# A change to a kernel

A Trainium2 kernel in Tile. Each change is traced through the code before it is run; then its result is given, and at the end why.

## The inputs

From the reference program:

~~~python
D_MODEL = 1024
BATCH = 1
SEQ = 1024
DEPTH = 2
N_MIXERS = 2
N_META = 16
Q_BLOCK = 128
META_PAD = Q_BLOCK - N_META
EPS = 1e-6
NEG_BIG = -1e30
CONV_EXPAND = 2
CONV_WIDTH = CONV_EXPAND * D_MODEL
CONV_KERNEL = 31
CONV_IN = 3 * CONV_WIDTH
DIFF_HEADS = 8
DIFF_HEAD_DIM = D_MODEL // DIFF_HEADS // 2
DIFF_V_DIM = 2 * DIFF_HEAD_DIM
DIFF_QK_WIDTH = 2 * DIFF_HEADS * DIFF_HEAD_DIM
DIFF_WIDTH = DIFF_HEADS * DIFF_V_DIM
DIFF_IN = 2 * DIFF_QK_WIDTH + 2 * DIFF_WIDTH
N_CONV_LAYERS = (DEPTH + 1) // 2
N_ATTN_LAYERS = DEPTH // 2
kernel_name = "interleaved_conformer_conv_diff_attention_trunk"
_drawn_inputs = setup_inputs
def setup_inputs(seed: int = 0) -> dict:
    key = jax.random.key(seed)
    ks = jax.random.split(key, 20)
    f32 = jnp.float32
    nrm = lambda k, shape, s: jax.random.normal(k, shape, f32) * s
    return {
        "x": nrm(ks[0], (BATCH, SEQ, D_MODEL), 1.0),
        "meta_tokens": nrm(ks[1], (N_META, D_MODEL), 1.0),
        "norm_gain": 1.0 + nrm(ks[2], (DEPTH, D_MODEL), 0.02),
        "final_norm_gain": 1.0 + nrm(ks[3], (D_MODEL,), 0.02),
        "conv_w_in": nrm(ks[4], (N_CONV_LAYERS, D_MODEL, CONV_IN), D_MODEL ** -0.5),
        "conv_dw_kernel": nrm(ks[5], (N_CONV_LAYERS, CONV_KERNEL, CONV_WIDTH), CONV_KERNEL ** -0.5),
        "conv_dw_bias": nrm(ks[6], (N_CONV_LAYERS, CONV_WIDTH), 0.01),
        "conv_ln_gain": 1.0 + nrm(ks[7], (N_CONV_LAYERS, CONV_WIDTH), 0.02),
        "conv_ln_bias": nrm(ks[8], (N_CONV_LAYERS, CONV_WIDTH), 0.01),
        "conv_w_out": nrm(ks[9], (N_CONV_LAYERS, CONV_WIDTH, D_MODEL), CONV_WIDTH ** -0.5),
        "attn_w_in": nrm(ks[10], (N_ATTN_LAYERS, D_MODEL, DIFF_IN), D_MODEL ** -0.5),
        "attn_lambda_q1": nrm(ks[11], (N_ATTN_LAYERS, DIFF_HEAD_DIM), 0.1),
        "attn_lambda_k1": nrm(ks[12], (N_ATTN_LAYERS, DIFF_HEAD_DIM), 0.1),
        "attn_lambda_q2": nrm(ks[13], (N_ATTN_LAYERS, DIFF_HEAD_DIM), 0.1),
        "attn_lambda_k2": nrm(ks[14], (N_ATTN_LAYERS, DIFF_HEAD_DIM), 0.1),
        "attn_subln_gain": 1.0 + nrm(ks[15], (N_ATTN_LAYERS, DIFF_V_DIM), 0.02),
        "attn_w_out": nrm(ks[16], (N_ATTN_LAYERS, DIFF_WIDTH, D_MODEL), DIFF_WIDTH ** -0.5),
    }
def setup_inputs(seed=0):
    import zlib
    import numpy as np
    out = dict(_drawn_inputs(seed))
    spreads = {}
    factors = {'norm_gain': 3.007,
     'final_norm_gain': 3.0,
     'conv_dw_bias': 7.074,
     'conv_ln_gain': 5.862,
     'conv_ln_bias': 8.0,
     'attn_lambda_k1': 2.695,
     'attn_lambda_q2': 2.694,
     'attn_lambda_k2': 4.03,
     'attn_subln_gain': 8.0}
    for name, (base, spread) in spreads.items():
        noise = np.random.default_rng([zlib.crc32(name.encode()), seed]).standard_normal(out[name].shape)
        drawn = base * np.exp(spread * noise) if base else spread * noise
        out[name] = __import__('jax').numpy.asarray(drawn.astype(out[name].dtype))
    for name, factor in factors.items():
        out[name] = (out[name] * factor).astype(out[name].dtype)
    return out
~~~

## The kernel

This version passes the check below. Parts that the changes do not touch are left out, as marked.

~~~python
import math
from contextlib import ExitStack
from itertools import zip_longest
import numpy as np
import concourse.bass as bass
import concourse.tile as tile
from concourse import mybir
from concourse._compat import with_exitstack
from concourse.masks import make_identity
F32 = mybir.dt.float32
F32R = mybir.dt.float32r
AF = mybir.ActivationFunctionType
ALU = mybir.AluOpType
PSUM = bass.MemoryType.PSUM
DRAM = bass.MemoryType.DRAM
P = 128
D = 1024
SEQ = 1024
META = 16
T = SEQ + META
KD = D // P
CW = 2048
CT = CW // P
TAPS = 31
HEADS = 8
HD = 64
EPS = 1e-6
LAMBDA_INIT = 0.8 - 0.6 * math.exp(-0.3 * 1)
BIG = 1e30
CH = [(0, 348), (348, 346), (694, 346)]
BANK = [(0, 512), (512, 512), (1024, 16)]
EV = (TAPS + 1) // 2
HT = T // 2
PAD = (TAPS - 1) // 2
POOL_C = 4
ZPAT = "0101010101010000"
AHEAD = 1
TLS = True
VR = 2
NSC = 3
WENG = "GGG"
KL = "G"
YL = "V"
WP = 800
HP = 500
ZP = 0
PSC = ()
LOOK = 5
YM = (5, 7, 11, 13, 15, 19, 23)
SE = "V"
NPART = 7
WARM = 8
WARM_P = 0
SQE = "AVAVAVAV_AAAAAAAA_AAAAAAAA"
SUE = "VPVPVPVP_GGGGGGGG_VGVGVGVG"
LOV = [(0, 2, 4, 6)] * 3
SR = "G"
SOE = "V"
SOH = 4
AGATE = [(7, 0)] * 3 + [(7, 1)] * 4
AQ = "GGGGGGG"
DIR0 = (False, False, False)
DIR1 = True
LOU = "VGVVVGVV_VVVVVVVG_VVVVVVVG"
GE = ("GV", "VG")
WL = "GG"
SP_R = 200
ORDER = "u0_t0_p0_u1_t1_p1_u2_t2_p2_s0_s1_s2"
FC = [(512, 256), (768, 256)]
HXM = 6
WB = 2
NP = 100
FWENG = "GV"
TAHEAD = 1
NORM0 = 1
NORM_D = 0
OUT0 = [(), (), (0,), (1, 5), (2,), (3, 6), (4,), (7,)]
POOL_0 = 3
LASTW = "GGVVVVVV"
POOL_F = 3
CWE = "VVVV"
FADD = "GVGVGVGV"
CP = 0
ZDQ = 1
STW = (3 * CT + 2,)
LNZ = 13
LN1 = 3
GREL = (6, 7)
LG = (1, 4, 7, 10, 13)
LAG = 3
RE = "GGGGGGGG"
RP = [(3, 0), (2, 0), (3, 1), (2, 1), (3, 2), (2, 2), (3, 3), (2, 3)]
OK = [(range(8), ())] * 2 + [(range(4), range(4, 8), (), ())] * 5
PRODUCTS = [
    (("+10", "+11"), ("+00",), ("+10", "-11")),
    (("+00", "+01"), ("+11",), ("-00", "+01")),
    (("+00",), ("+01", "-11"), ("+01", "+11")),
    (("+11",), ("+10", "-00"), ("+00", "+10")),
    (("+00", "+11"), ("+00", "+11"), ("+00", "+11")),
    (("+10", "-00"), ("+00", "+01"), ("+11",)),
    (("+01", "-11"), ("+10", "+11"), ("+00",)),
]
@with_exitstack
def trunk(
    ctx: ExitStack,
    tc: tile.TileContext,
    xt: bass.AP,
    xn: bass.AP,
    conv_in: bass.AP,
    conv_out: bass.AP,
    attn_in: bass.AP,
    attn_out: bass.AP,
# ... lines 113 to 118 left out
):
    nc = tc.nc
    V, A, G, PE, SP = nc.vector, nc.scalar, nc.gpsimd, nc.tensor, nc.sync
    gp = ctx.enter_context(tc.tile_pool(name="gp", bufs=1))
    dr = ctx.enter_context(tc.tile_pool(name="dr", bufs=1, space=DRAM))
    psg = ctx.enter_context(tc.tile_pool(name="pj", bufs=1, space=PSUM))
    def hn(name, shape=(P, 2, T), dt=F32R, last=False):
        return gp.tile(list(shape), dt, tag="hx" if last else "hn", name=name, bufs=1 if last else 7)
    def stage(n, name, dt=F32):
        return gp.tile([P, T], dt, tag=f"st{n % 2}", name=name, bufs=1)
    def proj(name):
        return psg.tile([P, 512], F32, tag="proj", name=name, bufs=2)
    def trans(name):
        return psg.tile([P, 512], F32, tag="trans", name=name, bufs=2)
    turn = [0]
    def mm(name):
        turn[0] += 1
        return (proj if turn[0] % 2 else trans)(name)
    scratch = []
    def small(name, w, bufs=4):
        return scratch[-1].tile([P, w], F32, tag="sm", name=name, bufs=bufs)
    ones = gp.tile([P, P], F32, name="ones")
    V.memset(ones, 1.0)
    ident = gp.tile([P, P], F32, name="ident")
    make_identity(nc, ident)
    zero = gp.tile([P, 1], F32, name="zero")
    V.memset(zero, 0.0)
    eps = gp.tile([P, 1], F32, name="eps")
    V.memset(eps, EPS)
    mod = gp.tile([P, KD, 3], F32, name="mod")
    sub_g = gp.tile([P, 1], F32, name="sub_g")
    def lo_part(eng, out_, full, hi):
        return eng.tensor_tensor(out=out_, in0=full, in1=hi, op=ALU.subtract)
    class Weights:
        def __init__(self, order, ahead, staged):
            self.staged, self.kept = staged, {}
            self.order, self.ahead, self.done, self.ready = order, ahead, 0, []
        def prepare(self):
            if self.done == len(self.order):
                return
            n = self.done
            src, eng, *rest = self.order[n]
            self.done += 1
            wf = gp.tile([P, KD, P], F32, tag="wf", name=f"wf{n}", bufs=2)
            SP.dma_start(out=wf, in_=src)
            if rest:
                for q in range(2):
                    ks = slice(4 * q, 4 * q + 4)
                    t = small(f"wo{n}_{q}", w=512).rearrange("p (k c) -> p k c", c=P)
                    SP.dma_start(out=t, in_=rest[0][:, ks])
                    WADD.tensor_tensor(out=wf[:, ks], in0=wf[:, ks], in1=t, op=rest[1])
            if n < 2:
                for q in range(2):
                    ks = slice(4 * q, 4 * q + 4)
                    (V if GE[n][q] == "V" else G).tensor_tensor(
                        out=wf[:, ks], in0=wf[:, ks], in1=mod[:, ks, 0:1].to_broadcast([P, 4, P]), op=ALU.mult
                    )
            keep = self.kept.get(n - len(self.order))
            if keep:
                wh, wl = keep()
            elif n in self.staged:
                wh, wl = stage(0, f"wh{n}", F32R), scratch[-1].tile([P, T], F32R, tag="vr", name=f"wl{n}", bufs=VR)
                wh, wl = [t[:, :D].rearrange("p (k c) -> p k c", c=P) for t in (wh, wl)]
            else:
                wh = gp.tile([P, KD, P], F32R, tag="wh", name=f"wh{n}", bufs=WB)
                wl = gp.tile([P, KD, P], F32R, tag="wl", name=f"wl{n}", bufs=WB)
            A.activation(out=wh, in_=wf, func=AF.Copy)
            lo_part(eng, wl, wf, wh.bitcast(F32))
            self.ready.append((wh, wl))
        def fill(self):
            while len(self.ready) <= self.ahead and self.done < len(self.order):
                self.prepare()
        def get(self):
            self.fill()
            return self.ready.pop(0)
    def passes(o, wh, wl, mh, ml, start=True, stop=True):
        n = len(wh)
        tot = 3 * n
        i = 0
        for a, b in ((wh, mh), (wh, ml), (wl, mh)):
            for k in range(n):
                PE.matmul(o, a[k], b[k], start=start and i == 0, stop=stop and i == tot - 1)
                i += 1
    def rstd_from(sumps, r, scale, c0, w, tmp=None, direct=False):
        x, t = tmp or (small("rs_x", w=w), small("rs_t", w=w))
        r = r[:, c0 : c0 + w]
        if not direct:
            V.tensor_scalar(out=x, in0=sumps, scalar1=scale, scalar2=EPS, op0=ALU.mult, op1=ALU.add)
            return row_rstd(x, r, t)
        A.activation(out=t, in_=sumps, func=AF.Ln, scale=scale, bias=eps)
        e = A.activation(out=r, in_=t, func=AF.Exp, scale=-0.5).ins
        V.tensor_scalar(out=x, in0=sumps, scalar1=scale, scalar2=EPS, op0=ALU.mult, op1=ALU.add)
        newton(x, r)
        return e
    def row_rstd(x, r, t=None):
        e = first_rstd(x, r, t)
        newton(x, r)
        return e
    def first_rstd(x, r, t=None):
        t = r if t is None else t
        A.activation(out=t, in_=x, func=AF.Ln)
        return A.activation(out=r, in_=t, func=AF.Exp, scale=-0.5).ins
    def newton(x, r):
        V.tensor_tensor(out=x, in0=x, in1=r, op=ALU.mult)
        V.scalar_tensor_tensor(out=x, in0=x, scalar=-0.5, in1=r, op0=ALU.mult, op1=ALU.mult)
        V.scalar_tensor_tensor(out=r, in0=x, scalar=1.5, in1=r, op0=ALU.add, op1=ALU.mult)
    def project(w, hh, hl, bank, chunks, release=False):
        wh, wl = w
        if release:
            os = [bank(ci) for ci in range(len(chunks))]
            for k in range(KD):
                for o, (c0, n) in zip(os, chunks):
# ... lines 231 to 234 left out
                    )
            for o, (c0, n) in zip(os, chunks):
                yield c0, n, o[:, :n]
            return
        for ci, (c0, n) in enumerate(chunks):
            o = bank(ci)
            passes(
                o[:, :n],
                [wh[:, k] for k in range(KD)],
                [wl[:, k] for k in range(KD)],
                [hh[k][:, c0 : c0 + n] for k in range(KD)],
                [hl[k][:, c0 : c0 + n] for k in range(KD)],
            )
            yield c0, n, o[:, :n]
    SMALL = {"V": V, "G": G}
    h1_d = dr.tile([KD, P, T], F32, name="h1_d")
    hsum = gp.tile([P, T], F32, name="hsum")
    z_after, z = [], 0
    for c in str(ZPAT).strip('z'):
        z_after.append(list(range(z, z + int(c, 16))))
        z += int(c, 16)
    z_after[-1] += range(z, CT)
    conv_weights = []
    FW = [V if c == "V" else G for c in FWENG]
    W3 = [V if c == "V" else G for c in WENG]
    for i in range(CT):
        conv_weights += [(conv_in[CT + i], V if i or WL[0] == "V" else G), (conv_in[i], V if i or WL[1] == "V" else G)]
        conv_weights += [(conv_in[2 * CT + z], V) for z in z_after[i]]
    WADD = G
    def quarter(pair, row, col):
        return conv_out[2 * pair + row, :, KD * col : KD * (col + 1)]
    for terms, _, _ in PRODUCTS:
        for pair in range(KD // 2):
            a, *b = [quarter(pair, int(t[-2]), int(t[-1])) for t in terms]
            eng = V if CWE[pair] == "V" else G
            conv_weights.append((a, eng, b[0], ALU.add if terms[1][0] == "+" else ALU.subtract) if b else (a, eng))
    conv_weights += [(attn_in[24], V), (attn_in[0], G), (attn_in[8], G)]
    for h in range(1, HEADS):
        conv_weights += [(attn_in[h], W3[0]), (attn_in[8 + h], W3[1]), (attn_in[24 + h], W3[2])]
    conv_weights += [(attn_out[m], FW[0]) for m in range(NPART)]
    conv_weights.append((attn_out[:, :, HEADS - 1, :].rearrange("m p c -> p m c"), FW[0]))
    conv_weights += [(attn_out[m], FW[0]) for m in range(NPART, KD)]
    conv_weights += [(attn_out[m], V if LASTW[m] == "V" else G) for m in range(KD)]
    weights = Weights(conv_weights, AHEAD, STW)
    with ExitStack() as st0:
        sb = st0.enter_context(tc.tile_pool(name="sb0", bufs=1))
        ps = st0.enter_context(tc.tile_pool(name="ps0", bufs=1, space=PSUM))
        scratch.append(sb)
        def big(name, dt=F32):
            return sb.tile([P, T], dt, tag="big", name=name, bufs=16)
        def buf(tag, name, dt=F32, bufs=2):
            return sb.tile([P, T], dt, tag=tag, name=name, bufs=bufs)
        def pair(name):
            return ps.tile([P, 1024], F32, tag="eo", name=name, bufs=2)
        def chunk_sums(name, terms):
            two = [pair(f"{name}_{j}") for j in range(2)]
            acc = [two[ci // 2][:, 512 * (ci % 2) : 512 * (ci % 2) + w] for ci, (_, w) in enumerate(CH)]
            for n, (t, last) in enumerate(terms):
                for ci, (c0, w) in enumerate(CH):
                    with tc.high_priority(offset=WP):
                        PE.matmul(acc[ci], ones, t[:, c0 : c0 + w], start=n == 0, stop=last)
            return acc
        chn = sb.tile([P, CT, TAPS + 3], F32, name="chn")
        x_t = [big(f"x{k}") for k in range(KD)]
        hp = [hn(f"hp{k}", last=k == KD - 1) for k in range(KD)]
        hh, hl = [t[:, 0] for t in hp], [t[:, 1] for t in hp]
        with tc.high_priority(offset=-WARM_P):
# ... lines 302 to 310 left out
        def load(ci):
            c0, w = CH[ci]
            cs = slice(c0, c0 + w)
            for k in range(KD):
                (A if ci == 0 and k % 2 else SP).dma_start(out=x_t[k][:, cs], in_=xt[k, :, cs])
# ... lines 316 to 333 left out
                        (V if e == "V" else G).tensor_tensor(out=sq, in0=sq, in1=tot[e], op=ALU.add)
# ... lines 335 to 339 left out
        def unscaled(ci):
            c0, w = CH[ci]
            cs = slice(c0, c0 + w)
            for k in range(KD):
                A.activation(out=hh[k][:, cs], in_=x_t[k][:, cs], func=AF.Copy)
                e = V if LOU.split("_")[ci][k] == "V" else G
                lo_part(e, hl[k][:, cs], x_t[k][:, cs], hh[k][:, cs].bitcast(F32))
        def scaled(ci):
            c0, w = CH[ci]
            cs = slice(c0, c0 + w)
            for k in range(KD):
                t = x_t[k][:, cs]
                V.scalar_tensor_tensor(
                    out=t, in0=t, scalar=mod[:, k, 0:1], in1=n0_r[:, cs], op0=ALU.mult, op1=ALU.mult
                )
                A.activation(out=hh[k][:, cs], in_=t, func=AF.Copy)
                lo_part(V if k in LOV[ci] else G, hl[k][:, cs], t, hh[k][:, cs].bitcast(F32))
        def first_strips(ci):
            for n, (kind, w_) in enumerate((("g", gw), ("u", uw))):
                o = last_pair[:, 512 * n : 512 * n + 512] if ci == 2 else mm(f"{kind}0_{ci}")
                (gates0, ups0)[n].extend(project(w_, hh, hl, lambda _: o, CH[ci : ci + 1]))
        gates0, ups0 = [], []
        SP.dma_start(out=mod, in_=model)
# ... lines 363 to 373 left out
        SP.dma_start(out=chn, in_=chan)
        SP.dma_start(out=sub_g, in_=subln)
        sz_d = dr.tile([2, CT, P, HT], F32, name="sz_d")
        QT = HT // 2
        def part(t, n):
            return t.rearrange("p (two s) -> p two s", two=2)[:, :, n * QT : n * QT + QT]
        ZQ = A if ZDQ else SP
        z_silu = []
        def z_gate(i):
            s = stage(i, f"sz{i}")
            with tc.high_priority(offset=WP):
                w_ = weights.get()
            zs = project(w_, hh, hl, lambda ci: mm(f"z{i}_{ci}"), CH, i == CT - 1)
            for c0, w, o in zs:
                A.activation(out=s[:, c0 : c0 + w], in_=o, func=AF.Copy)
            z_silu.append(A.activation(out=s, in_=s, func=AF.Silu).ins)
            for n in range(2):
                ZQ.dma_start(out=sz_d[n, i].rearrange("p (two s) -> p two s", two=2), in_=part(s, n))
        wc = sb.tile([P, CT, EV], F32, name="wc")
        V.tensor_copy(out=wc[:, :, 0:1], in_=chn[:, :, 0:1])
        V.tensor_tensor(out=wc[:, :, 1:EV], in0=chn[:, :, 2:TAPS:2], in1=chn[:, :, 1 : TAPS - 1 : 2], op=ALU.add)
        def odd_even(c0, w):
            for par in range(2):
                lo, hi = max(c0, par * HT), min(c0 + w, (par + 1) * HT)
                if hi > lo:
                    yield par, lo - par * HT, hi - par * HT, lo - c0, hi - c0
        v_t = []
        for i in range(CT):
            vr = sb.tile([P, 2, PAD + HT], F32, tag="vr", name=f"vr{i}", bufs=VR)
            with tc.high_priority(offset=HP):
                V.memset(vr[:, :, :PAD], 0.0)
                if i:
                    gw, uw = weights.get(), weights.get()
            gates = project(gw, hh, hl, lambda ci: mm(f"g{i}_{ci}"), CH) if i else gates0
            ups = project(uw, hh, hl, lambda ci: mm(f"u{i}_{ci}"), CH) if i else ups0
            with tc.high_priority(offset=HP):
                for ci, ((c0, w, o), (_, _, u)) in enumerate(zip(gates, ups)):
                    s = small(f"sig{i}", w=w)
                    if i == 0 and f"u{ci}" not in ORDER:
                        with tc.issue_after(last_exp):
                            A.activation(out=s, in_=o, func=AF.Sigmoid)
                    elif i:
                        A.activation(out=s, in_=o, func=AF.Sigmoid)
                    else:
                        r = n0_r[:, c0 : c0 + w]
                        V.tensor_tensor(out=s, in0=o, in1=r, op=ALU.mult)
                        with tc.issue_after(last_exp):
                            A.activation(out=s, in_=s, func=AF.Sigmoid)
                        (V if SR == "V" else G).tensor_tensor(out=s, in0=s, in1=r, op=ALU.mult)
                    for par, s0, s1, o0, o1 in odd_even(c0, w):
                        V.tensor_tensor(
                            out=vr[:, par, PAD + s0 : PAD + s1], in0=u[:, o0:o1], in1=s[:, o0:o1], op=ALU.mult
                        )
            xs = sb.tile([P, PAD + HT], F32, tag="xs", name=f"xs{i}", bufs=2)
            V.tensor_tensor(out=xs, in0=vr[:, 0], in1=vr[:, 1], op=ALU.add)
            def tap(k):
                return chn[:, i, k : k + 1]
            def ctap(k):
                return wc[:, i, k : k + 1]
            bias = tap(TAPS)
            pb = sb.tile([P, 2, HT + 1], F32, tag="pa", name=f"pb{i}", bufs=2)
            odd, cp = pb[:, 0], pb[:, 1, :HT]
            jobs = [(odd, vr[:, 1, a : a + HT + 1], tap(2 * a + 1), a == 0) for a in range(EV - 1)]
            jobs += [(cp, xs[:, a : a + HT], ctap(a), a == 0) for a in range(POOL_C)]
            pr = None
            for n, (dst, src, w, first) in enumerate(jobs):
                if first:
                    A.activation(out=dst, in_=src, func=AF.Copy, scale=w)
                    continue
                if pr is None:
                    pr, half = sb.tile([P, 2, HT + 1], F32, tag="row", name=f"pr{i}_{n}", bufs=2), 0
                else:
                    half = 1
                d = pr[:, half, : dst.shape[-1]]
                A.activation(out=d, in_=src, func=AF.Copy, scale=w)
                G.tensor_tensor(out=dst, in0=d, in1=dst, op=ALU.add)
                if half:
                    pr = None
            if POOL_C:
                G.tensor_tensor(out=cp, in0=odd[:, 1:], in1=cp, op=ALU.subtract)
            ev, co = pair(f"ev{i}")[:, :HT], pair(f"od{i}")[:, :HT]
            ev_jobs = [(ev, vr[:, 0, a : a + HT], tap(2 * a), a == 0) for a in range(EV)]
            co_jobs = [(co, xs[:, a : a + HT], ctap(a), a == POOL_C) for a in range(POOL_C, EV)]
# ... lines 457 to 475 left out
        for (c0, w), o in zip(CH, chunk_sums("mean_ps", [(hsum, True)])):
# ... lines 477 to 488 left out
        HK = CT // 2
        ln_r, lx = buf("row", "ln_r"), buf("vr", "ln_x")
        with tc.issue_after(*z_silu[LNZ : LNZ + 1]):
            A.preload_act_table_set("natural_log_exp_and_others")
        with tc.high_priority(offset=WP):
            for n in range(2):
                acc = pair(f"var_ps{n}").rearrange("p (two c) -> p two c", two=2)[:, :, :QT]
                for j, t in enumerate((sq_sum[G], sq_sum[V])):
                    for par in range(2):
                        PE.matmul(acc[:, par], ones, part(t, n)[:, par], start=j == 0, stop=j == 1)
                x = part(lx, n)
                V.tensor_scalar(out=x, in0=acc, scalar1=1.0 / CW, scalar2=EPS, op0=ALU.mult, op1=ALU.add)
                first_rstd(x, part(ln_r, n))
                if n == 0:
                    newton(x, part(ln_r, n))
        done = []
        def nat(t):
            return t.rearrange("p (s two) -> p two s", two=2)
        def y_part(k, n, last):
            i = k
            if k % 2 == 0:
                szr.append(sb.tile([P, 2, 2, QT], F32, tag="pa", name=f"szr{k}_{n}", bufs=2))
                with tc.issue_after(*loads[-1:]) if loads else ExitStack():
                    load = SP.dma_start(
                        out=szr[-1].rearrange("p i two s -> p i (two s)"),
                        in_=sz_d[n, i : i + 2].rearrange("i p c -> p i c"),
                    )
                loads.append(load.ins)
            s = szr[-1][:, k % 2]
            t = part(v_t[i], n)
            with tc.issue_after(*done[-LOOK:][:1]) if len(done) >= LOOK else ExitStack():
                V.tensor_tensor(out=t, in0=t, in1=part(ln_r, n), op=ALU.mult)
            silu = A.activation(
                out=t, in_=t, func=AF.Silu, scale=chn[:, i, TAPS + 1 : TAPS + 2],
                bias=chn[:, i, TAPS + 2 : TAPS + 3],
            ).ins
            if last:
                with tc.issue_after(silu):
                    A.preload_act_table_set("natural_log_exp_and_others")
            (V if len(y) in YM else G).tensor_tensor(out=t, in0=t, in1=s, op=ALU.mult)
            return t
        szr, loads, y = [], [], {}
        def block(name, k):
            n = int(name[2])
            kk = k + HK * int(name[1])
            if (kk, n) not in y:
                y[kk, n] = y_part(kk, n, len(y) == 2 * CT - 1)
            return y[kk, n]
        def operand(p, tiles, ks):
            terms = PRODUCTS[p][1]
            for k in ks:
                if p == 0 and k == LN1:
                    newton(part(lx, 1), part(ln_r, 1))
                if p == len(PRODUCTS) - 1:
                    t = sb.tile([P, 2, HT], F32R, tag="big", name=f"b{p}_{k}", bufs=16)
                else:
                    if k % 2 == 0:
                        twos.append(hn(f"b{p}_{k}", (P, 2, 2, HT)))
                    t = twos[-1][:, k % 2]
                tiles.append((t[:, 0], t[:, 1]))
                hi, lo = nat(t[:, 0]), nat(t[:, 1])
                full = block(terms[0], k)
                if len(terms) > 1:
                    b = block(terms[1], k)
                    total = sb.tile([P, HT], F32, tag="xs", name=f"bs{p}_{k}", bufs=2)
                    total = nat(total)
                    (G if FADD[k] == "G" else V).tensor_tensor(
                        out=total, in0=full, in1=b, op=ALU.add if terms[1][0] == "+" else ALU.subtract
                    )
                    full = total
                A.activation(out=hi, in_=full, func=AF.Copy)
                done.append(lo_part(V, lo, full, hi.bitcast(F32)).ins)
        twos, c_t = [], {}
        hx = hn("hx", dt=F32, last=True)
        c_t[1], c_t[3] = buf("row", "c1"), buf("vr", "c3", bufs=VR)
        c_t[5], c_t[7] = hx[:, 0], hx[:, 1]
        c_t[6] = hsum
        def accumulator(name, pr):
            if pr % 2 == 0:
                return [mm(f"{name}_{c}")[:, :QT] for c in range(2)]
            t = pair(name)
            return [t[:, 512 * c : 512 * c + QT] for c in range(2)]
        def add_product(p, pr, acc):
            for t in PRODUCTS[p][2]:
                m, n = 2 * pr + int(t[1]), int(t[2])
                for c, o in enumerate(acc):
                    cs = slice(n * HT + c * QT, n * HT + c * QT + QT)
                    if p < 2:
                        A.activation(out=c_t[m][:, cs], in_=o, func=AF.Copy, scale=1.0 if t[0] == "+" else -1.0)
                    else:
                        V.tensor_tensor(
                            out=c_t[m][:, cs], in0=c_t[m][:, cs], in1=o, op=ALU.add if t[0] == "+" else ALU.subtract
                        )
        def multiply(o, w, b, k):
            for c in range(2):
                cs = slice(c * QT, c * QT + QT)
                passes(
                    o[c], [w[0][:, k]], [w[1][:, k]], [b[k][0][:, cs]], [b[k][1][:, cs]],
                    start=k == 0, stop=k == HK - 1,
                )
        h2 = {}
        def next_operand(m, halves):
            if m not in h2:
                h2[m] = hn(f"g{m}", last=m == HXM)
            g1 = mod[:, m, 1:2]
            for n in halves:
                cs = slice(n * HT, n * HT + HT)
                hi, lo = h2[m][:, 0, cs], h2[m][:, 1, cs]
                A.activation(out=hi, in_=c_t[m][:, cs], func=AF.Copy, scale=g1)
                V.scalar_tensor_tensor(
                    out=lo, in0=c_t[m][:, cs], scalar=g1, in1=hi.bitcast(F32), op0=ALU.mult, op1=ALU.subtract
                )
        def finish(m):
            SP.dma_start(out=h1_d[m], in_=c_t[m])
            sq = stage(1, "hsq") if m == KD - 2 else big(f"hsq{m}")
            A.activation(out=sq, in_=c_t[m], func=AF.Square)
            if m == 4:
                total.append(stage(0, "total"))
            if not total:
                total.append(sq)
            else:
                (V if m == KD - 2 else G).tensor_tensor(
                    out=total[-1], in0=sq, in1=total[0 if m == 4 else -1], op=ALU.add
                )
        total = []
        def residual(m):
            r = buf("pa", f"xr{m}")
            SP.dma_start(out=r, in_=xn[m])
            (V if RE[m] == "V" else G).tensor_tensor(out=c_t[m], in0=c_t[m], in1=r, op=ALU.add)
        b = []
        operand(0, b, range(HK))
        for p in range(len(PRODUCTS)):
            pairs = range(KD // 2)
            nxt = []
            if p == 1:
                c_t[0], c_t[2], c_t[4] = buf("vr", "c0", bufs=VR), stage(0, "c2"), stage(1, "c4")
            if p < 2:
                with tc.high_priority(offset=CP):
                    ws = [weights.get(), weights.get()]
                os = [accumulator(f"c{p}_{pr}", pr) for pr in range(2)]
                for k in range(HK + LAG):
                    for pr, kk in ((0, k), (1, k - LAG)):
                        if 0 <= kk < HK:
                            multiply(os[pr], ws[pr], b, kk)
                for pr in range(2):
                    add_product(p, pr, os[pr])
                pairs = range(2, KD // 2)
            for n, pr in enumerate(pairs):
                with tc.high_priority(offset=CP):
                    w = weights.get()
                o = accumulator(f"c{p}_{pr}", pr)
                for k in range(HK):
                    multiply(o, w, b, k)
                add_product(p, pr, o)
                for m in range(KD):
                    if RP[m] == (p, pr):
                        residual(m)
                if p + 1 < len(PRODUCTS):
                    operand(p + 1, nxt, OK[p][n])
                if p == len(PRODUCTS) - 2:
                    next_operand(2 * pr + 1, range(2))
                    finish(2 * pr + 1)
                if p == len(PRODUCTS) - 1:
                    next_operand(2 * pr, range(2))
                    finish(2 * pr)
            b = nxt
        hh, hl = [h2[k][:, 0] for k in range(KD)], [h2[k][:, 1] for k in range(KD)]
        total = total[-1]
    with ExitStack() as st1:
        sb = st1.enter_context(tc.tile_pool(name="sb1", bufs=1))
        ps = st1.enter_context(tc.tile_pool(name="ps1", bufs=1, space=PSUM))
        scratch.append(sb)
        def qk(name, shape=(P, T), dt=F32R):
            return sb.tile(list(shape), dt, tag="qk", name=name, bufs=10)
        def pt(name, shape=(P, T), dt=F32):
            return sb.tile(list(shape), dt, tag="p", name=name, bufs=4)
        def ev(name):
            return sb.tile([P, 512], F32, tag="ev", name=name, bufs=2)
        def bank(tag, name, bufs):
            return ps.tile([P, 512], F32, tag=tag, name=name, bufs=bufs)
        def score(name):
            return bank("score", name, NSC)
        rst = hsum
        nx = pt("nx")
        with tc.high_priority(offset=NP):
            for ci, (c0, w) in enumerate(CH):
                acc = trans(f"n1_{ci}")[:, :w]
                PE.matmul(acc, ones, total[:, c0 : c0 + w], start=True, stop=True)
                rstd_from(acc, rst, 1.0 / D, c0, w, (nx[:, c0 : c0 + w], rst[:, c0 : c0 + w]), DIR1)
        rt = gp.tile([P, 9], F32, name="rt")
        rt_ps = trans("rt_ps")
# ... lines 680 to 691 left out
        SP.dma_start(out=base, in_=dist)
        lv = small("lv", w=4 * HD)
        SP.dma_start(out=lv[0:1], in_=lam_vec)
        lp = small("lp", w=2 * HD)
        ls = gp.tile([1, 4], F32, name="ls")
# ... lines 697 to 703 left out
        A.activation(out=ls[:, 0:2], in_=ls[:, 0:2], func=AF.Exp)
        V.tensor_tensor(out=ls[:, 2:3], in0=ls[:, 1:2], in1=ls[:, 0:1], op=ALU.subtract)
        V.tensor_scalar(out=ls[:, 3:4], in0=ls[:, 2:3], scalar1=-LAMBDA_INIT, scalar2=None, op0=ALU.add)
        nl_ps = trans("nl_ps")
        PE.matmul(nl_ps[:, 0:1], ones[0:1, :], ls[:, 3:4], start=True, stop=True)
        neg_lam = gp.tile([P, 1], F32, name="neg_lam")
        V.tensor_copy(out=neg_lam, in_=nl_ps[:, 0:1])
        sub_s = gp.tile([P, 1], F32, name="sub_s")
        V.tensor_scalar(out=sub_s, in0=sub_g, scalar1=1.0 - LAMBDA_INIT, scalar2=None, op0=ALU.mult)
        v_d = dr.tile([HEADS, P, 2, 8, P], F32, name="v_d")
        vm_d = dr.tile([HEADS, 80, 4, P], F32, name="vm_d")
# ... lines 715 to 719 left out
        def at(name, shape):
            return sb.tile(list(shape), F32R, tag="at", name=name, bufs=6)
        def value_weights(half):
            if half == 0:
                w = [qk(f"wv0_{n}", (P, 2, 512)) for n in range(KD)]
            else:
                w = [at(f"wv1_{n}", (P, 2, 512)) for n in range(KD - 2)]
                two = sb.tile([P, 2, 2, 512], F32R, tag="v", name="wv1_v", bufs=1)
                w += [two[:, 0], two[:, 1]]
            wvh, wvl = w[: KD // 2], w[KD // 2 :]
            for j in range(4):
                wf = gp.tile([P, KD, P], F32, tag="wf", name=f"wf{half}_{j}", bufs=2)
# ... lines 732 to 738 left out
        def values(half, wvh, wvl):
            hs = slice(4 * half, 4 * half + 4)
            def heads(t):
                return t.rearrange("p (h e) -> p h e", h=4)
            for b in range(9):
# ... lines 744 to 756 left out
                else:
                    hm = sb.tile([P, KD, 2, r], F32R, tag="y2", name=f"hm{half}", bufs=2)
# ... lines 759 to 792 left out
        za_d = dr.tile([HEADS, P, SEQ], F32, name="za_d")
        ya_d = dr.tile([HEADS, P, 2, SEQ], F32, name="ya_d")
        RQ = [(META, 512), (META + 512, 512)]
# ... lines 796 to 837 left out
        ones_r = sb.tile([P, P], F32R, name="ones_r")
        A.activation(out=ones_r, in_=ones, func=AF.Copy)
        cor = sb.tile([80, 256], F32R, name="cor")
        A.activation(out=cor, in_=zero[:80].to_broadcast([80, 256]), func=AF.Copy)
        y_last, pool_ops = [], {}
        def attention(h, q2, k2, kl, sz):
            slope = 2.0 ** -(8.0 * (h + 1) / HEADS)
            vt = sb.tile([P, 2, 8, P], F32R, tag="v", name=f"v{h}", bufs=1)
            vm = sb.tile([80, 4, P], F32R, tag="vm", name=f"vm{h}", bufs=1)
# ... lines 847 to 849 left out
            for j in range(4):
# ... lines 851 to 854 left out
                for half in range(2):
# ... lines 856 to 860 left out
                    for m in range(2):
                        ms = slice(64 * m, 64 * m + 64)
                        p = pt(f"p{h}_{i}_{m}")
                        st = gp.tile([P, 8], F32, tag="stat", name=f"st{h}_{i}_{m}", bufs=6)
# ... lines 865 to 941 left out
                if h < SOH:
                    sr = sb.tile([P, 2, 256], F32R, tag="y2", name=f"sr{h}_{j}", bufs=2)
# ... lines 944 to 957 left out
                if h == HEADS - 1 and j < 2:
                    if j == 0:
                        y_last.append([sb.tile([P, 512], F32R, tag="ev", name=f"y0{u}", bufs=2) for u in range(2)])
                    yh, yl = [t[:, js] for t in y_last[0]]
                else:
                    y2 = sb.tile([P, 2, 256], F32R, tag="y2", name=f"yb{h}_{j}", bufs=2)
# ... lines 964 to 974 left out
        for half in range(2):
# ... lines 976 to 982 left out
        def strip_pair(make):
            return lambda: [make(u)[:, :D].rearrange("p (k c) -> p k c", c=P) for u in range(2)]
        def kept_v():
            two = sb.tile([P, 2, D], F32R, tag="v", name="wo_v", bufs=1)
            return [two[:, u].rearrange("p (k c) -> p k c", c=P) for u in range(2)]
# ... lines 988 to 992 left out
        last = HEADS - 1
# ... lines 994 to 1000 left out
        f_t.append(stage(0, "f7")[:, :SEQ])
        def heads_out(m, c0, w, wh, wl, k0, k1, split):
            cs = slice(c0, c0 + w)
            o = proj(f"ao{m}_{c0}_{k0}")[:, :w]
# ... lines 1005 to 1017 left out
            return V.tensor_tensor(out=f_t[m][:, cs], in0=o, in1=f_t[m][:, cs], op=ALU.add).ins
        def squares(m, c0, w, tot, apart=False):
            cs = slice(c0, c0 + w)
            sq = pt(f"fsq{m}_{c0}", (P, w))
            A.activation(out=sq, in_=f_t[m][:, cs], func=AF.Square)
            if tot is not None and not apart:
                G.tensor_tensor(out=sq, in0=sq, in1=tot, op=ALU.add)
            return sq
        def norm_scale(c0, w, terms, pre=()):
            cs = slice(c0, c0 + w)
            acc = bank("oo", f"ft{c0}", 1)[:, :w]
            for n, sq in enumerate(terms):
                PE.matmul(acc, ones, sq, start=n == 0, stop=n == len(terms) - 1)
            x, t, r = (pt(f"f{v}{c0}", (P, w)) for v in "xtr")
            for m in pre:
                A.activation(out=f_t[m][:, cs], in_=f_t[m][:, cs], func=AF.Copy, scale=mod[:, m, 2:3])
            rstd_from(acc, r, 1.0 / D, 0, w, (x, t), True)
            return r
        def norm_out(m, c0, w, r, pre=(), to=None):
            f = f_t[m][:, c0 : c0 + w]
            o = f if to is None else to
            if m in pre:
                G.tensor_tensor(out=o, in0=f, in1=r, op=ALU.mult)
            else:
                V.scalar_tensor_tensor(out=o, in0=f, scalar=mod[:, m, 2:3], in1=r, op0=ALU.mult, op1=ALU.mult)
            if to is None:
                SP.dma_start(out=out[m, :, c0 : c0 + w], in_=f)
# ... lines 1045 to 1061 left out
        weights.ahead = TAHEAD
        strips, tot0, pairs = [], tot, [f2[:, :, 768:]]
        pre0 = range(KD - POOL_0, KD)
        for c0, w in FC:
# ... lines 1066 to 1083 left out
            if c0 + w == SEQ:
                outs[:2] = f_t[0][:, c0:], f_t[1][:, c0:]
                for m in range(2, KD, 2):
                    t = ev(f"fo{m}")[:, : 2 * w] if m < 6 else sb.tile([P, 2 * w], F32, tag="y2", name="fo6", bufs=2)
# ... lines 1088 to 1095 left out
def _strips(w):
    kd, n = w.shape
    return np.ascontiguousarray(w.reshape(kd // P, P, n // P, P).transpose(2, 1, 0, 3))
def _arrays(i):
# ... lines 1100 to 1106 left out
    return {
        "xt": np.concatenate([h[0::2], h[1::2]], axis=0).T.reshape(KD, P, T),
        "xn": h.T.reshape(KD, P, T),
        "conv_in": _strips(i["conv_w_in"][0]),
        "conv_out": _strips(i["conv_w_out"][0]),
        "attn_in": _strips(i["attn_w_in"][0]),
        "attn_out": _strips(i["attn_w_out"][0]),
        "chan": chan.reshape(TAPS + 3, CT, P).transpose(2, 1, 0),
        "model": model.reshape(3, KD, P).transpose(2, 1, 0),
        "lam_vec": np.stack(
# ... lines 1117 to 1121 left out
def _program(arrays):
    import concourse.bacc as bacc
    nc = bacc.Bacc("TRN2", target_bir_lowering=False, num_devices=1)
    args = [
        nc.dram_tensor(n, a.shape, mybir.dt.from_np(a.dtype), kind="ExternalInput").ap() for n, a in arrays.items()
    ]
    args.append(nc.dram_tensor("out", (KD, P, SEQ), F32, kind="ExternalOutput").ap())
    with tile.TileContext(nc, schedule_with_timeline_sim=TLS) as tc:
        trunk(tc, *args)
    return nc
def kernel(**inputs):
    from concourse.bass_utils import run_bass_kernel_spmd
    arrays = {n: np.ascontiguousarray(a) for n, a in _arrays({n: np.asarray(a) for n, a in inputs.items()}).items()}
    nc = _program(arrays)
    r = run_bass_kernel_spmd(nc, [arrays], core_ids=[0])
    return np.ascontiguousarray(r.results[0]["out"].reshape(D, SEQ).T)[None]
~~~

## The check

Each version is built for the chip and then run in the instruction-level simulator with its race detector on. The run must end, and the outputs must be finite and agree with the reference within bounds. A version can fail by a data race, a semaphore race, a deadlock, NaN or inf, wrong values, a read of memory that it has not written, or a refusal by the build. The simulator fills memory that was never written with NaN and refuses most reads of bytes that still belong to an earlier tile. Tile gives a tile its slot at its first write; tiles of one tag take their slots in the order in which the code first writes them, while other ready work may be reordered; a deadlock over slots is found when the kernel is built.

## Change 1, to the kernel above

~~~diff
--- before.py
+++ after.py
@@ -78,8 +78,7 @@
 POOL_0 = 3
 LASTW = "GGVVVVVV"
 POOL_F = 3
-CWE = "VVVV"
-FADD = "GVGVGVGV"
+CWE = "VV"
 CP = 0
 ZDQ = 1
 STW = (3 * CT + 2,)
@@ -88,18 +87,8 @@
 GREL = (6, 7)
 LG = (1, 4, 7, 10, 13)
 LAG = 3
-RE = "GGGGGGGG"
-RP = [(3, 0), (2, 0), (3, 1), (2, 1), (3, 2), (2, 2), (3, 3), (2, 3)]
-OK = [(range(8), ())] * 2 + [(range(4), range(4, 8), (), ())] * 5
-PRODUCTS = [
-    (("+10", "+11"), ("+00",), ("+10", "-11")),
-    (("+00", "+01"), ("+11",), ("-00", "+01")),
-    (("+00",), ("+01", "-11"), ("+01", "+11")),
-    (("+11",), ("+10", "-00"), ("+00", "+10")),
-    (("+00", "+11"), ("+00", "+11"), ("+00", "+11")),
-    (("+10", "-00"), ("+00", "+01"), ("+11",)),
-    (("+01", "-11"), ("+10", "+11"), ("+00",)),
-]
+SQA = "GGGGGGGV"
+OK = [(), (), range(0, 3), range(3, 6), range(6, 9), range(9, 12), range(12, 14), range(14, 16)]
 @with_exitstack
 def trunk(
     ctx: ExitStack,
@@ -157,16 +146,10 @@
             if self.done == len(self.order):
                 return
             n = self.done
-            src, eng, *rest = self.order[n]
+            src, eng = self.order[n]
             self.done += 1
             wf = gp.tile([P, KD, P], F32, tag="wf", name=f"wf{n}", bufs=2)
             SP.dma_start(out=wf, in_=src)
-            if rest:
-                for q in range(2):
-                    ks = slice(4 * q, 4 * q + 4)
-                    t = small(f"wo{n}_{q}", w=512).rearrange("p (k c) -> p k c", c=P)
-                    SP.dma_start(out=t, in_=rest[0][:, ks])
-                    WADD.tensor_tensor(out=wf[:, ks], in0=wf[:, ks], in1=t, op=rest[1])
             if n < 2:
                 for q in range(2):
                     ks = slice(4 * q, 4 * q + 4)
@@ -260,14 +243,11 @@
     for i in range(CT):
         conv_weights += [(conv_in[CT + i], V if i or WL[0] == "V" else G), (conv_in[i], V if i or WL[1] == "V" else G)]
         conv_weights += [(conv_in[2 * CT + z], V) for z in z_after[i]]
-    WADD = G
-    def quarter(pair, row, col):
-        return conv_out[2 * pair + row, :, KD * col : KD * (col + 1)]
-    for terms, _, _ in PRODUCTS:
-        for pair in range(KD // 2):
-            a, *b = [quarter(pair, int(t[-2]), int(t[-1])) for t in terms]
-            eng = V if CWE[pair] == "V" else G
-            conv_weights.append((a, eng, b[0], ALU.add if terms[1][0] == "+" else ALU.subtract) if b else (a, eng))
+    def out_strip(m, half):
+        return conv_out[m, :, KD * half : KD * (half + 1)], V if CWE[half] == "V" else G
+    conv_weights += [out_strip(m, half) for half in range(2) for m in range(2)]
+    conv_weights += [out_strip(m, half) for m in range(2, KD) for half in range(2)]
+    conv_weights += [out_strip(m, half) for m in range(KD) for half in range(2)]
     conv_weights += [(attn_in[24], V), (attn_in[0], G), (attn_in[8], G)]
     for h in range(1, HEADS):
         conv_weights += [(attn_in[h], W3[0]), (attn_in[8 + h], W3[1]), (attn_in[24 + h], W3[2])]
@@ -516,8 +496,11 @@
                 loads.append(load.ins)
             s = szr[-1][:, k % 2]
             t = part(v_t[i], n)
+            src = t
+            if n:
+                t = sb.tile([P, 2, QT], F32, tag="xs", name=f"y{k}_{n}", bufs=2)
             with tc.issue_after(*done[-LOOK:][:1]) if len(done) >= LOOK else ExitStack():
-                V.tensor_tensor(out=t, in0=t, in1=part(ln_r, n), op=ALU.mult)
+                V.tensor_tensor(out=t, in0=src, in1=part(ln_r, n), op=ALU.mult)
             silu = A.activation(
                 out=t, in_=t, func=AF.Silu, scale=chn[:, i, TAPS + 1 : TAPS + 2],
                 bias=chn[:, i, TAPS + 2 : TAPS + 3],
@@ -525,67 +508,52 @@
             if last:
                 with tc.issue_after(silu):
                     A.preload_act_table_set("natural_log_exp_and_others")
-            (V if len(y) in YM else G).tensor_tensor(out=t, in0=t, in1=s, op=ALU.mult)
+            (V if n * CT + k in YM else G).tensor_tensor(out=t, in0=t, in1=s, op=ALU.mult)
             return t
-        szr, loads, y = [], [], {}
-        def block(name, k):
-            n = int(name[2])
-            kk = k + HK * int(name[1])
-            if (kk, n) not in y:
-                y[kk, n] = y_part(kk, n, len(y) == 2 * CT - 1)
-            return y[kk, n]
-        def operand(p, tiles, ks):
-            terms = PRODUCTS[p][1]
+        szr, loads = [], []
+        def operand(n, ks):
             for k in ks:
-                if p == 0 and k == LN1:
+                if n == 0 and k == LN1:
                     newton(part(lx, 1), part(ln_r, 1))
-                if p == len(PRODUCTS) - 1:
-                    t = sb.tile([P, 2, HT], F32R, tag="big", name=f"b{p}_{k}", bufs=16)
+                full = y_part(k, n, n == 1 and k == CT - 1)
+                if n:
+                    t = sb.tile([P, 2, HT], F32R, tag="big", name=f"b{n}_{k}", bufs=16)
                 else:
                     if k % 2 == 0:
-                        twos.append(hn(f"b{p}_{k}", (P, 2, 2, HT)))
+                        twos.append(hn(f"b{n}_{k}", (P, 2, 2, HT), last=k == CT - 2))
                     t = twos[-1][:, k % 2]
-                tiles.append((t[:, 0], t[:, 1]))
+                b[n].append((t[:, 0], t[:, 1]))
                 hi, lo = nat(t[:, 0]), nat(t[:, 1])
-                full = block(terms[0], k)
-                if len(terms) > 1:
-                    b = block(terms[1], k)
-                    total = sb.tile([P, HT], F32, tag="xs", name=f"bs{p}_{k}", bufs=2)
-                    total = nat(total)
-                    (G if FADD[k] == "G" else V).tensor_tensor(
-                        out=total, in0=full, in1=b, op=ALU.add if terms[1][0] == "+" else ALU.subtract
-                    )
-                    full = total
                 A.activation(out=hi, in_=full, func=AF.Copy)
                 done.append(lo_part(V, lo, full, hi.bitcast(F32)).ins)
-        twos, c_t = [], {}
-        hx = hn("hx", dt=F32, last=True)
-        c_t[1], c_t[3] = buf("row", "c1"), buf("vr", "c3", bufs=VR)
-        c_t[5], c_t[7] = hx[:, 0], hx[:, 1]
-        c_t[6] = hsum
-        def accumulator(name, pr):
-            if pr % 2 == 0:
+        twos, b = [], [[], []]
+        homes = [
+            lambda name: buf("row", name), lambda name: hsum, lambda name: stage(1, name),
+            lambda name: buf("vr", name, bufs=VR), lambda name: sb.tile([P, T], F32, name=name),
+            lambda name: buf("vr", name, bufs=VR), lambda name: buf("row", name), lambda name: buf("pa", name),
+        ]
+        c_t = {}
+        def accumulator(name, m):
+            if m % 2 == 0:
                 return [mm(f"{name}_{c}")[:, :QT] for c in range(2)]
             t = pair(name)
             return [t[:, 512 * c : 512 * c + QT] for c in range(2)]
-        def add_product(p, pr, acc):
-            for t in PRODUCTS[p][2]:
-                m, n = 2 * pr + int(t[1]), int(t[2])
-                for c, o in enumerate(acc):
-                    cs = slice(n * HT + c * QT, n * HT + c * QT + QT)
-                    if p < 2:
-                        A.activation(out=c_t[m][:, cs], in_=o, func=AF.Copy, scale=1.0 if t[0] == "+" else -1.0)
-                    else:
-                        V.tensor_tensor(
-                            out=c_t[m][:, cs], in0=c_t[m][:, cs], in1=o, op=ALU.add if t[0] == "+" else ALU.subtract
-                        )
-        def multiply(o, w, b, k):
+        def multiply(o, w, n, k):
+            wh, wl = w[k // HK]
             for c in range(2):
                 cs = slice(c * QT, c * QT + QT)
                 passes(
-                    o[c], [w[0][:, k]], [w[1][:, k]], [b[k][0][:, cs]], [b[k][1][:, cs]],
-                    start=k == 0, stop=k == HK - 1,
+                    o[c], [wh[:, k % HK]], [wl[:, k % HK]], [b[n][k][0][:, cs]], [b[n][k][1][:, cs]],
+                    start=k == 0, stop=k == CT - 1,
                 )
+        def add_residual(m, n, o):
+            r = sb.tile([P, HT], F32, tag="xr", name=f"xr{m}_{n}", bufs=2)
+            SP.dma_start(out=r, in_=xn[m, :, n * HT : n * HT + HT])
+            if m not in c_t:
+                c_t[m] = homes[m](f"c{m}")
+            for c in range(2):
+                cs = slice(n * HT + c * QT, n * HT + c * QT + QT)
+                V.tensor_tensor(out=c_t[m][:, cs], in0=o[c], in1=r[:, c * QT : c * QT + QT], op=ALU.add)
         h2 = {}
         def next_operand(m, halves):
             if m not in h2:
@@ -598,62 +566,49 @@
                 V.scalar_tensor_tensor(
                     out=lo, in0=c_t[m][:, cs], scalar=g1, in1=hi.bitcast(F32), op0=ALU.mult, op1=ALU.subtract
                 )
-        def finish(m):
-            SP.dma_start(out=h1_d[m], in_=c_t[m])
-            sq = stage(1, "hsq") if m == KD - 2 else big(f"hsq{m}")
-            A.activation(out=sq, in_=c_t[m], func=AF.Square)
-            if m == 4:
-                total.append(stage(0, "total"))
-            if not total:
-                total.append(sq)
-            else:
-                (V if m == KD - 2 else G).tensor_tensor(
-                    out=total[-1], in0=sq, in1=total[0 if m == 4 else -1], op=ALU.add
-                )
-        total = []
-        def residual(m):
-            r = buf("pa", f"xr{m}")
-            SP.dma_start(out=r, in_=xn[m])
-            (V if RE[m] == "V" else G).tensor_tensor(out=c_t[m], in0=c_t[m], in1=r, op=ALU.add)
-        b = []
-        operand(0, b, range(HK))
-        for p in range(len(PRODUCTS)):
-            pairs = range(KD // 2)
-            nxt = []
-            if p == 1:
-                c_t[0], c_t[2], c_t[4] = buf("vr", "c0", bufs=VR), stage(0, "c2"), stage(1, "c4")
-            if p < 2:
-                with tc.high_priority(offset=CP):
-                    ws = [weights.get(), weights.get()]
-                os = [accumulator(f"c{p}_{pr}", pr) for pr in range(2)]
-                for k in range(HK + LAG):
-                    for pr, kk in ((0, k), (1, k - LAG)):
-                        if 0 <= kk < HK:
-                            multiply(os[pr], ws[pr], b, kk)
-                for pr in range(2):
-                    add_product(p, pr, os[pr])
-                pairs = range(2, KD // 2)
-            for n, pr in enumerate(pairs):
-                with tc.high_priority(offset=CP):
-                    w = weights.get()
-                o = accumulator(f"c{p}_{pr}", pr)
-                for k in range(HK):
-                    multiply(o, w, b, k)
-                add_product(p, pr, o)
-                for m in range(KD):
-                    if RP[m] == (p, pr):
-                        residual(m)
-                if p + 1 < len(PRODUCTS):
-                    operand(p + 1, nxt, OK[p][n])
-                if p == len(PRODUCTS) - 2:
-                    next_operand(2 * pr + 1, range(2))
-                    finish(2 * pr + 1)
-                if p == len(PRODUCTS) - 1:
-                    next_operand(2 * pr, range(2))
-                    finish(2 * pr)
-            b = nxt
+        def squares_sum(m, n):
+            ns = slice(n * HT, n * HT + HT)
+            if m == 0:
+                A.activation(out=total[:, ns], in_=c_t[m][:, ns], func=AF.Square)
+                return
+            sq = sb.tile([P, HT], F32, tag="xs", name=f"hsq{m}_{n}", bufs=2)
+            A.activation(out=sq, in_=c_t[m][:, ns], func=AF.Square)
+            (V if SQA[m] == "V" else G).tensor_tensor(out=total[:, ns], in0=sq, in1=total[:, ns], op=ALU.add)
+        def strip_weights(m):
+            with tc.high_priority(offset=CP):
+                return [weights.get(), weights.get()]
+        operand(0, range(CT))
+        with tc.high_priority(offset=CP):
+            ws = [[weights.get()], [weights.get()]]
+        os = [accumulator(f"c0_{m}", m) for m in range(2)]
+        for k in range(CT + LAG):
+            for m, kk in ((0, k), (1, k - LAG)):
+                if 0 <= kk < CT:
+                    if kk == HK:
+                        with tc.high_priority(offset=CP):
+                            ws[m].append(weights.get())
+                    multiply(os[m], ws[m], 0, kk)
+        for m in range(2):
+            add_residual(m, 0, os[m])
+        total = stage(0, "total")
+        for m in range(2):
+            squares_sum(m, 0)
+        for n in range(2):
+            for m in range(0 if n else 2, KD):
+                w = strip_weights(m)
+                if n:
+                    next_operand(m, [0])
+                o = accumulator(f"c{n}_{m}", m)
+                for k in range(CT):
+                    multiply(o, w, n, k)
+                add_residual(m, n, o)
+                squares_sum(m, n)
+                if n == 0:
+                    operand(1, OK[m])
+                else:
+                    next_operand(m, [1])
+                    SP.dma_start(out=h1_d[m], in_=c_t[m])
         hh, hl = [h2[k][:, 0] for k in range(KD)], [h2[k][:, 1] for k in range(KD)]
-        total = total[-1]
     with ExitStack() as st1:
         sb = st1.enter_context(tc.tile_pool(name="sb1", bufs=1))
         ps = st1.enter_context(tc.tile_pool(name="ps1", bufs=1, space=PSUM))
@@ -1121,7 +1076,7 @@
     }
 def _program(arrays):
     import concourse.bacc as bacc
-    nc = bacc.Bacc("TRN2", target_bir_lowering=False, num_devices=1)
+    nc = bacc.Bacc("TRN2", target_bir_lowering=False, num_devices=1, dynamic_dma_scratch_size=8192)
     args = [
         nc.dram_tensor(n, a.shape, mybir.dt.from_np(a.dtype), kind="ExternalInput").ap() for n, a in arrays.items()
     ]
~~~

### Trace

1. The diff, hunk by hunk.
- Constants: `CWE` has two letters; `FADD`, `RE`, `RP` and `PRODUCTS` go; `SQA` is new; `OK` becomes eight ranges.
- `Weights.prepare`: the two-strip sum is dropped, and with it the `wo` tiles of tag `sm`.
- Weight list: half strips of `conv_out`, 4 + 12 + 16 = 32 entries, replace the product quarters.
- `y_part`: for n = 1 the result goes to a new tile of tag `xs` (bufs 2) instead of in place in `v_t`.
- `operand(n, ks)`: n = 0 goes to seven `hn` tiles and one `hx`; n = 1 goes to sixteen tiles of tag `big`.
- `homes`: c0 `row`, c1 `hsum`, c2 `st1`, c3 `vr`, c4 an own tile, c5 `vr`, c6 `row`, c7 `pa`.
- `multiply`, `add_residual` (tag `xr`), `squares_sum` (tag `xs`) and the main loop are rewritten; `total` sits in `st0`.
- `_program`: the DMA scratch is set to 8192.

2. Weight indices. The gate and z part gives 2·16 + 16 = 48 entries, 0 to 47. Entries 48 to 51 are (m0,h0), (m1,h0), (m0,h1), (m1,h1). The pre-loop gets take 48 and 49; at kk = 8, m = 0 takes 50 and later m = 1 takes 51. The loop for n = 0, m = 2..7 takes 12, and n = 1 takes 16. The total is 32, so every get matches its strip. `conv_out` comes from `_strips` with 16 row blocks, so `conv_out[m, :, 8*half : 8*half+8]` has shape [P, 8, P], equal to `wf`.

3. Do the weight slots cycle? `STW` = (50,), so strip 50 uses `stage(0)` and one `vr` slot. Strip 51 is prepared in get(50), at m = 0, kk = 8, when strip 48's eight blocks have all been issued; WB = 2 slots hold 48 and 49, and 51 takes 48's. Strip 52 is prepared in get(51), after m = 1 has issued its eight blocks of 49. This closes. `total = stage(0, "total")` follows the last use of wh50, so `st0` closes too.

4. Operand shapes. HT = 520 and QT = 260. The `xs` tile y is [P, 2, 260]; `nat(t[:, 0])` is "p (s two) -> p two s", also [P, 2, 260]. The slots agree: [P, 2, 2, 520] and [P, 2, 1040] are both 2080 words. `OK[2..7]` covers 0-2, 3-5, 6-8, 9-11, 12-13, 14-15, all sixteen. With k = 3 first in its range, `szr[-1]` is still the pair loaded at k = 2.

5. Tag `hn`/`hx`. Eight tiles b0 occupy 7 + 1 slots until the n = 0, m = 7 products. g0 is first written in the n = 1 loop, after those products in code; g6 takes `hx`. No instruction before them needs g0. Closed. Tag `big`: b1_k wants a slot, and `src` of `y_part(k, 1)` is the last read of `v_t[k]`, which precedes b1_k's write. The appends to `v_t` are in left-out lines, so its slot map is not printed in full.

6. Tag `vr` (VR = 2). `ln_x` is last touched by `newton(part(lx, 1), ...)` at k = 3 of `operand(0)`. wl50 is last read by m = 0, kk = 15. c3 and c5 come afterwards and need two slots, both freed. Closed.

7. Tag `pa` (bufs 2). The order is ... szr10_1, szr12_1, c7, szr14_1. c7 takes the slot of szr10_1, whose readers are y10 and y11 (emitted at m = 5). szr14_1 takes that of szr12_1, read by y12 and y13 (emitted at m = 6). Nothing here waits forwards on its own.

8. Tag `row` (bufs 2). The printed tiles after the convolution are `ln_r = buf("row", ...)`, then c0, then c6. Is one of the first two free when c6 is written?
- c0 is written at `add_residual(0, 0, ...)` and `add_residual(0, 1)`, and read up to n = 1, m = 0, among others by `next_operand(0, [0])`, `next_operand(0, [1])` and `SP.dma_start(out=h1_d[m], in_=c_t[m])`.
- `ln_r` is read by `V.tensor_tensor(out=t, in0=src, in1=part(ln_r, n), op=ALU.mult)` in every y_part, the last one being y_part(15, 1) in `operand(1, OK[7])`.
- c6 is first written in `add_residual(6, 0, os)` at n = 0, m = 6. At that point in the code the reads for k = 12..15 of n = 1 are still to come: `OK[6]` = 12..13 follows in the same trip, `OK[7]` = 14..15 in the next.
So c0 and `ln_r` hold both slots, and c6 needs one of them to be released.

9. Could the scheduler run y_part(12..15, 1) first, while c6 waits, since other ready work may be reordered? Their result tiles are of tag `xs`, bufs 2, in code order. In trip m = 6, `squares_sum(6, 0)` comes before `operand(1, OK[6])`, and its `sq = sb.tile([P, HT], F32, tag="xs", name="hsq6_0")` is first written by `A.activation(out=sq, in_=c_t[m][:, ns], func=AF.Square)`, which reads c6. Hence y12_1 cannot be first written before hsq6_0. The chain is: c6 waits for a `row` slot; hsq6_0 waits for c6; y12_1 waits for hsq6_0 by tag order; `ln_r` is released only after the multiply for y15_1, which is behind y12_1. Releasing c0 instead is no way out: its last readers are in the n = 1 loop, and `add_residual(0, 1)` needs products over all sixteen b[1] tiles, including k = 12..15. This is a closed cycle on any schedule.

10. Is the count of two sound? In the version before, `row` held `ln_r` and c1 at this point, c7 was in `hx`, and no third long-lived tile was asked for. `buf` has `bufs=2` by default, and the call for c6 does not override it. The left-out lines 477 to 488 could add further users of `row`, but not give a third slot to this call.

11. The remaining places. `add_residual`: one PSUM input and one SBUF input on V, output in SBUF, legal. `n == 0` squares write `total[:, 0:520]` before the adds; m = 0, n = 1 writes the other half first. Matmul groups: start at k = 0 in each bank, stop at k = 15, with the two column halves in separate banks. Space: c4 adds 4160 bytes and `xr` 4160, 8320 in all. The scratch argument names 8192 bytes fewer; the Trainium skill's SBUF page puts the default descriptor reserve at 16 KiB per partition. The widest printed `small` in the first scope falls from 512 to 348 words over four slots, another 2560 bytes. Net growth does not show a refusal.

12. Weighing. Weights, shapes, the matmul groups and the other tags traced close. The `row` tag has three simultaneous holders, `ln_r`, c0 and c6, for two slots, and the `xs` order bars the reads that would free `ln_r`. That is met while the build allocates slots, before any value is computed. The forecast is a deadlock.

Verdict before the run: it deadlocks (chance of passing: 4 in 100).

### Result

The version deadlocked.

~~~text
DeadlockException: Deadlock detected!
Tile c6_7004 (needed by I-7005, InstTensorTensor from kernel.py::556) is waiting for a slot of tag 'row' of pool 'sb0' (bufs=2); all of that tag's slots are held by c0_6314, ln_r_5964.
Tile szr14_1_7143 (needed by I-7144, InstDMACopy from kernel.py::492) is waiting for a slot of tag 'pa' of pool 'sb0' (bufs=2); all of that tag's slots are held by c7_7137, szr12_1_7010.
Tile xr1_1_7393 (needed by I-7394, InstDMACopy from kernel.py::551) is waiting for a slot of tag 'xr' of pool 'sb0' (bufs=2); all of that tag's slots are held by xr0_1_7273, xr6_0_7002.
Tile wh68_7289 (needed by I-7291, InstActivation from kernel.py::168) is waiting for a slot of tag 'wh' of pool 'gp' (bufs=2); all of that tag's slots are held by wh65_7162, wh67_7283.
Tile wf70_7409 (needed by I-7410, InstDMACopy from kernel.py::152) is waiting for a slot of tag 'wf' of pool 'gp' (bufs=2); all of that tag's slots are held by wf68_7287, wf69_7403.
If the tiles on a line above must be live at the same time, raise bufs= for their tag or give some of them another tag.
  line 1090, in kernel: nc = _program(arrays)
  line 1084, in _program: with tile.TileContext(nc, schedule_with_timeline_sim=TLS) as tc:
~~~

## Trying a fix

Steps 8 and 9 found it: c6_7004 needs `row`, held by c0_6314 and ln_r_5964. The other lines follow from it. The second-half operands must finish before trip m = 6, freeing `ln_r`; spreading `OK` over trips 2 to 5 does this without another 4160-byte tile.

~~~diff
--- before.py
+++ after.py
@@ -89,5 +89,5 @@
 LAG = 3
 SQA = "GGGGGGGV"
-OK = [(), (), range(0, 3), range(3, 6), range(6, 9), range(9, 12), range(12, 14), range(14, 16)]
+OK = [(), (), range(0, 4), range(4, 8), range(8, 12), range(12, 16), (), ()]
 @with_exitstack
 def trunk(
~~~

All sixteen operands are still made, the last in trip m = 5, so the last read of `ln_r` precedes c6 in code and depends on nothing behind c6. Then hsq6_0 has no y tile after it, and c7 follows szr14_1 into the slot of szr12_1. No space is added. Left-out `big` holders, total SBUF space or a later fault that the deadlock hid remain the risk. Chance of passing: 85 in 100.

The patched version passed the check.

The run confirms that ending the n = 1 operands in trip m = 5 closes the `row` cycle; nothing ran on a chip. It is a cure: c0 and c6 are the two claims left once `ln_r` is released. "must finish before trip m = 6" is too strong: another home for c6 in `homes` would also remove the third claim, if it fits. The patch gives up interleaving operand work with trips m = 6 and 7.

## Why change 1 failed

The deciding rule is the stated slot order: tiles of one tag are first written in code order, so a waiting first write bars every later one of its tag, even where that later work would free the slot. Before the change, `row` held only `ln_r` and c1 during the products, and c6 was `hsum`, so no third tile claimed a slot.

On a chip. The build stops while the instructions are being ordered, so no program exists and nothing reaches a chip.

The trace in hindsight. Steps 8 and 9 decided it, and both hold: step 8 counts the holders, and step 9 shows that the `xs` order leaves no schedule that frees one.

Step 10 left open whether left-out lines add other `row` users; its conclusion did not depend on that, and the message lists no further holder. Step 7 read the `pa` order correctly, since the readers that would free its slot are held back only by the `row` cycle. The message says nothing of the `big` map in step 5 or the space in step 11. The patched version keeps the same tiles, tags and `bufs`, and its pass supports both.

To carry over. When long-lived result tiles are placed in a tag that another tile still occupies, count the tiles live at each first write against `bufs`, and check whether a second tag's write order keeps the reads that would free a slot behind the waiting write.
